# Rebalancing the input normalisation, the memory-weight splits and the preparation of the block-product operands between engines

A Trainium2 kernel in Tile, reviewed for correctness before it was run.

## The reference

~~~python
import math
import jax, jax.numpy as jnp
from jax import lax
import numpy as np
D_MODEL = 1024
BATCH = 1
SEQ = 1024
DEPTH = 1
DEC_BATCH = 8
DEC_SEQ = 1
PAST_LEN = 8192
PAGE_SIZE = 128
N_M_HEADS = 4
M_HEAD_DIM = D_MODEL // N_M_HEADS
M_WIDTH = N_M_HEADS * M_HEAD_DIM
CHUNK = 64
POOL_WINDOWS = (2, 4, 8, 16)
N_POOL_GROUPS = len(POOL_WINDOWS)
POOL_GROUP_DIM = D_MODEL // N_POOL_GROUPS
POOL_WIDTH = N_POOL_GROUPS * POOL_GROUP_DIM
POOL_BUF = max(POOL_WINDOWS) - 1
N_MEM = 256
N_X_HEADS = 4
X_HEAD_DIM = D_MODEL // N_X_HEADS
X_WIDTH = N_X_HEADS * X_HEAD_DIM
D_FF = ((8 * D_MODEL // 3 + 127) // 128) * 128
CONV_WIDTH = 3
N_BRANCH = 3
ALPHA = (2.0 * DEPTH) ** 0.25
BETA = (8.0 * DEPTH) ** -0.25
LN_EPS = 1e-5
NEG = -1e30
IN_SPLITS = (M_WIDTH, M_WIDTH, M_WIDTH, M_WIDTH, N_M_HEADS, N_M_HEADS, POOL_WIDTH, X_WIDTH, N_BRANCH * D_MODEL)
IN_WIDTH = sum(IN_SPLITS)
IN_OFFSETS = tuple(int(v) for v in np.cumsum(IN_SPLITS)[:-1])
F_GATE_OFF = 4 * M_WIDTH + N_M_HEADS
kernel_name = "hybrid_mlstm_pool_memxattn_step"
def layer_norm(x, g, b):
    xf = x.astype(jnp.float32)
    mu = jnp.mean(xf, axis=-1, keepdims=True)
    var = jnp.mean(jnp.square(xf - mu), axis=-1, keepdims=True)
    return ((xf - mu) * lax.rsqrt(var + LN_EPS) * g.astype(jnp.float32) + b.astype(jnp.float32)).astype(x.dtype)
def mlstm_chunkwise(q, k, v, ig, lf, C0, n0, m0):
    B, L, H, Dk = q.shape
    f32 = jnp.float32
    Lc = min(CHUNK, L)
    nc = -(-L // Lc)
    pad = nc * Lc - L
    q = q.astype(f32)
    k = k.astype(f32) * (Dk ** -0.5)
    v = v.astype(f32)
    ig = ig.astype(f32)
    lf = lf.astype(f32)
    if pad:
        p4 = ((0, 0), (0, pad), (0, 0), (0, 0))
        p3 = ((0, 0), (0, pad), (0, 0))
        q, k, v = jnp.pad(q, p4), jnp.pad(k, p4), jnp.pad(v, p4)
        ig = jnp.pad(ig, p3, constant_values=NEG)
        lf = jnp.pad(lf, p3)
    def to_chunks(t):
        return jnp.moveaxis(t.reshape((B, nc, Lc) + t.shape[2:]), 1, 0)
    causal = jnp.tril(jnp.ones((Lc, Lc), dtype=bool))[None, :, :, None]
    def step(carry, inp):
        C, n, m = carry
        qc, kc, vc, ic, fc = inp
        b = jnp.cumsum(fc, axis=1)
        a = ic - b
        mt = b + jnp.maximum(m[:, None, :], lax.cummax(a, axis=1))
        inter = jnp.exp(m[:, None, :] + b - mt)
        logd = a[:, None, :, :] + b[:, :, None, :] - mt[:, :, None, :]
        dmat = jnp.exp(jnp.where(causal, logd, NEG))
        s = jnp.einsum('bthd,bshd->btsh', qc, kc) * dmat
        num = jnp.einsum('btsh,bshd->bthd', s, vc) + inter[..., None] * jnp.einsum('bthd,bhde->bthe', qc, C)
        den = jnp.sum(s, axis=2) + inter * jnp.einsum('bthd,bhd->bth', qc, n)
        h = num / jnp.maximum(jnp.abs(den), jnp.exp(-mt))[..., None]
        mL = mt[:, -1]
        bL = b[:, -1]
        ws = jnp.exp(a + bL[:, None] - mL[:, None])
        decay = jnp.exp(m + bL - mL)
        kw = kc * ws[..., None]
        C_new = decay[..., None, None] * C + jnp.einsum('bshd,bshe->bhde', kw, vc)
        n_new = decay[..., None] * n + jnp.sum(kw, axis=1)
        return (C_new, n_new, mL), h
    (C, n, m), h = lax.scan(step, (C0.astype(f32), n0.astype(f32), m0.astype(f32)),
                            tuple(to_chunks(t) for t in (q, k, v, ig, lf)))
    h = jnp.moveaxis(h, 0, 1).reshape(B, nc * Lc, H, Dk)[:, :L]
    return h, C, n, m
def pool_mix(u, buf, pos0, w_pool, pool_scale):
    B, L, _ = u.shape
    P = POOL_BUF
    ext = jnp.concatenate([buf.astype(u.dtype), u], axis=1)
    extf = ext.astype(jnp.float32)
    cs = jnp.concatenate([jnp.zeros((B, 1, POOL_WIDTH), jnp.float32), jnp.cumsum(extf, axis=1)], axis=1)
    pos = pos0 + jnp.arange(L, dtype=jnp.int32)
    outs = []
    for g, w in enumerate(POOL_WINDOWS):
        lo, hi = g * POOL_GROUP_DIM, (g + 1) * POOL_GROUP_DIM
        wsum = cs[:, P + 1:P + 1 + L, lo:hi] - cs[:, P + 1 - w:P + 1 - w + L, lo:hi]
        cnt = jnp.minimum(w, pos + 1).astype(jnp.float32)[None, :, None]
        outs.append(wsum / cnt - extf[:, P:, lo:hi])
    d = jnp.stack(outs, axis=2).astype(u.dtype)
    y = jnp.einsum('blgc,gce->blge', d, w_pool).reshape(B, L, POOL_WIDTH) * pool_scale
    return y, ext[:, -P:]
def mem_kv(mem, w_kv):
    B = mem.shape[0]
    kv = (mem @ w_kv).reshape(B, N_MEM, 2, N_X_HEADS, X_HEAD_DIM)
    return kv[:, :, 0], kv[:, :, 1]
def mem_xattn(xq, mk, mv, w_x_out):
    B, L, _ = xq.shape
    q = xq.reshape(B, L, N_X_HEADS, X_HEAD_DIM).astype(jnp.float32)
    s = jnp.einsum('blhd,bmhd->bhlm', q, mk.astype(jnp.float32)) * (X_HEAD_DIM ** -0.5)
    p = jax.nn.softmax(s, axis=-1)
    o = jnp.einsum('bhlm,bmhd->blhd', p, mv.astype(jnp.float32)).astype(xq.dtype)
    return o.reshape(B, L, X_WIDTH) @ w_x_out
def conv_ffn(x, buf, w_up, conv_w, conv_b, w_down):
    L = x.shape[1]
    hup = x @ w_up
    ext = jnp.concatenate([buf.astype(hup.dtype), hup], axis=1)
    c = ext[:, 0:L] * conv_w[0] + ext[:, 1:L + 1] * conv_w[1] + ext[:, 2:L + 2] * conv_w[2] + conv_b
    a, b = jnp.split(c, 2, axis=-1)
    return (jax.nn.gelu(a) * b) @ w_down, ext[:, -(CONV_WIDTH - 1):]
def trunk_layer(x, mk, mv, C0, n0, m0, pbuf, cbuf, pos0,
                w_in, b_in, mh_g, w_m_out, w_pool, pool_scale, w_x_out, w_o,
                ln1_g, ln1_b, w_up, conv_w, conv_b, w_down, ln2_g, ln2_b):
    B, L, _ = x.shape
    proj = x @ w_in + b_in
    q, k, v, o, ig, fg, u, xq, gates = jnp.split(proj, IN_OFFSETS, axis=-1)
    hs = lambda t: t.reshape(B, L, N_M_HEADS, M_HEAD_DIM)
    lf = jax.nn.log_sigmoid(fg.astype(jnp.float32))
    ht, C, n, m = mlstm_chunkwise(hs(q), hs(k), hs(v), ig, lf, C0, n0, m0)
    hc = jax.nn.sigmoid(hs(o).astype(jnp.float32)) * ht
    mu = jnp.mean(hc, axis=-1, keepdims=True)
    var = jnp.mean(jnp.square(hc - mu), axis=-1, keepdims=True)
    hn = (hc - mu) * lax.rsqrt(var + LN_EPS) * mh_g.reshape(N_M_HEADS, M_HEAD_DIM).astype(jnp.float32)
    y_m = hn.reshape(B, L, M_WIDTH).astype(x.dtype) @ w_m_out
    y_p, pbuf_new = pool_mix(u, pbuf, pos0, w_pool, pool_scale)
    y_x = mem_xattn(xq, mk, mv, w_x_out)
    g = jax.nn.sigmoid(gates.reshape(B, L, N_BRANCH, D_MODEL))
    mix = (g[:, :, 0] * y_m + g[:, :, 1] * y_p + g[:, :, 2] * y_x) @ w_o
    x = layer_norm(ALPHA * x + mix, ln1_g, ln1_b)
    f, cbuf_new = conv_ffn(x, cbuf, w_up, conv_w, conv_b, w_down)
    x = layer_norm(ALPHA * x + f, ln2_g, ln2_b)
    return (x, C.astype(C0.dtype), n.astype(n0.dtype), m.astype(m0.dtype),
            pbuf_new.astype(pbuf.dtype), cbuf_new.astype(cbuf.dtype))
def setup_inputs(seed: int = 0) -> dict:
    key = jax.random.key(seed)
    ks = iter(jax.random.split(key, 40))
    def nrm(shape, scale):
        return scale * jax.random.normal(next(ks), shape, jnp.float32)
    d = {}
    d['x_prompt'] = nrm((BATCH, SEQ, D_MODEL), 1.0)
    d['mem_prompt'] = nrm((BATCH, N_MEM, D_MODEL), 1.0)
    d['x_sample'] = nrm((DEC_BATCH, DEC_SEQ, D_MODEL), 1.0)
    d['cache_mem_k'] = nrm((DEPTH, DEC_BATCH, N_MEM, N_X_HEADS, X_HEAD_DIM), 1.0)
    d['cache_mem_v'] = nrm((DEPTH, DEC_BATCH, N_MEM, N_X_HEADS, X_HEAD_DIM), 1.0)
    d['state_C'] = nrm((DEPTH, DEC_BATCH, N_M_HEADS, M_HEAD_DIM, M_HEAD_DIM), 1.0)
    d['state_n'] = nrm((DEPTH, DEC_BATCH, N_M_HEADS, M_HEAD_DIM), 1.0)
    d['state_m'] = nrm((DEPTH, DEC_BATCH, N_M_HEADS), 1.0)
    d['state_pool'] = nrm((DEPTH, DEC_BATCH, POOL_BUF, POOL_WIDTH), 1.0)
    d['state_conv'] = nrm((DEPTH, DEC_BATCH, CONV_WIDTH - 1, 2 * D_FF), 1.0)
    d['ln_in_g'] = 1.0 + nrm((D_MODEL,), 0.02)
    d['ln_in_b'] = nrm((D_MODEL,), 0.02)
    d['w_in'] = nrm((DEPTH, D_MODEL, IN_WIDTH), D_MODEL ** -0.5)
    b_in = nrm((DEPTH, IN_WIDTH), 0.02)
    d['b_in'] = b_in.at[:, F_GATE_OFF:F_GATE_OFF + N_M_HEADS].add(jnp.linspace(3.0, 6.0, N_M_HEADS))
    d['mh_g'] = 1.0 + nrm((DEPTH, M_WIDTH), 0.02)
    d['w_m_out'] = nrm((DEPTH, M_WIDTH, D_MODEL), M_WIDTH ** -0.5)
    d['w_pool'] = nrm((DEPTH, N_POOL_GROUPS, POOL_GROUP_DIM, POOL_GROUP_DIM), POOL_GROUP_DIM ** -0.5)
    d['pool_scale'] = 1.0 + nrm((DEPTH, POOL_WIDTH), 0.02)
    d['w_mem_kv'] = nrm((DEPTH, D_MODEL, 2 * X_WIDTH), D_MODEL ** -0.5)
    d['w_x_out'] = nrm((DEPTH, X_WIDTH, D_MODEL), X_WIDTH ** -0.5)
    d['w_o'] = nrm((DEPTH, D_MODEL, D_MODEL), BETA * D_MODEL ** -0.5)
    d['ln1_g'] = 1.0 + nrm((DEPTH, D_MODEL), 0.02)
    d['ln1_b'] = nrm((DEPTH, D_MODEL), 0.02)
    d['w_up'] = nrm((DEPTH, D_MODEL, 2 * D_FF), D_MODEL ** -0.5)
    d['conv_w'] = nrm((DEPTH, CONV_WIDTH, 2 * D_FF), CONV_WIDTH ** -0.5)
    d['conv_b'] = nrm((DEPTH, 2 * D_FF), 0.02)
    d['w_down'] = nrm((DEPTH, D_FF, D_MODEL), BETA * D_FF ** -0.5)
    d['ln2_g'] = 1.0 + nrm((DEPTH, D_MODEL), 0.02)
    d['ln2_b'] = nrm((DEPTH, D_MODEL), 0.02)
    return d
def reference(x_prompt, mem_prompt, x_sample, cache_mem_k, cache_mem_v, state_C, state_n, state_m,
              state_pool, state_conv, ln_in_g, ln_in_b, w_in, b_in, mh_g, w_m_out, w_pool, pool_scale,
              w_mem_kv, w_x_out, w_o, ln1_g, ln1_b, w_up, conv_w, conv_b, w_down, ln2_g, ln2_b):
    dt = x_prompt.dtype
    xp = layer_norm(x_prompt, ln_in_g, ln_in_b)
    xs = layer_norm(x_sample, ln_in_g, ln_in_b)
    pC, pn, pm, ppool, pconv, pmk, pmv = [], [], [], [], [], [], []
    sC, sn, sm, spool, sconv = [], [], [], [], []
    for l in range(DEPTH):
        w = (w_in[l], b_in[l], mh_g[l], w_m_out[l], w_pool[l], pool_scale[l], w_x_out[l], w_o[l],
             ln1_g[l], ln1_b[l], w_up[l], conv_w[l], conv_b[l], w_down[l], ln2_g[l], ln2_b[l])
        mk, mv = mem_kv(mem_prompt, w_mem_kv[l])
        xp, C1, n1, m1, pb1, cb1 = trunk_layer(
            xp, mk, mv,
            jnp.zeros((BATCH, N_M_HEADS, M_HEAD_DIM, M_HEAD_DIM), dt),
            jnp.zeros((BATCH, N_M_HEADS, M_HEAD_DIM), dt),
            jnp.zeros((BATCH, N_M_HEADS), dt),
            jnp.zeros((BATCH, POOL_BUF, POOL_WIDTH), dt),
            jnp.zeros((BATCH, CONV_WIDTH - 1, 2 * D_FF), dt),
            0, *w)
        pC.append(C1); pn.append(n1); pm.append(m1); ppool.append(pb1); pconv.append(cb1)
        pmk.append(mk); pmv.append(mv)
        xs, C2, n2, m2, pb2, cb2 = trunk_layer(
            xs, cache_mem_k[l], cache_mem_v[l], state_C[l], state_n[l], state_m[l],
            state_pool[l], state_conv[l], PAST_LEN, *w)
        sC.append(C2); sn.append(n2); sm.append(m2); spool.append(pb2); sconv.append(cb2)
    return (xp, xs,
            jnp.stack(pC), jnp.stack(pn), jnp.stack(pm), jnp.stack(ppool), jnp.stack(pconv),
            jnp.stack(pmk), jnp.stack(pmv),
            jnp.stack(sC), jnp.stack(sn), jnp.stack(sm), jnp.stack(spool), jnp.stack(sconv))
_first_inputs = setup_inputs
def setup_inputs(seed=0):
    import zlib
    import numpy as np
    out = dict(_first_inputs(seed))
    spreads = {}
    factors = {'cache_mem_k': 2.745,
     'mh_g': 8.0,
     'pool_scale': 8.0,
     'ln1_b': 2.706,
     'conv_b': 6.21,
     'ln2_g': 3.122,
     'ln2_b': 2.739}
    for name, (base, spread) in spreads.items():
        noise = np.random.default_rng([zlib.crc32(name.encode()), seed]).standard_normal(out[name].shape)
        drawn = base * np.exp(spread * noise) if base else spread * noise
        out[name] = __import__('jax').numpy.asarray(drawn.astype(out[name].dtype))
    for name, factor in factors.items():
        out[name] = (out[name] * factor).astype(out[name].dtype)
    return out
_narrow_inputs = setup_inputs
def setup_inputs(seed=0):
    out = dict(_narrow_inputs(seed))
    wider = {'mh_g': 4.34, 'pool_scale': 4.98, 'ln2_g': 3.52, 'ln2_b': 3.51}
    for name, times in wider.items():
        mean = out[name].mean()
        out[name] = (mean + times * (out[name] - mean)).astype(out[name].dtype)
    return out
_drawn_inputs = setup_inputs
def setup_inputs(seed=0):
    import zlib
    import numpy as np
    out = dict(_drawn_inputs(seed))
    spreads = {}
    factors = {}
    for name, (base, spread) in spreads.items():
        noise = np.random.default_rng([zlib.crc32(name.encode()), seed]).standard_normal(out[name].shape)
        drawn = base * np.exp(spread * noise) if base else spread * noise
        out[name] = __import__('jax').numpy.asarray(drawn.astype(out[name].dtype))
    for name, factor in factors.items():
        out[name] = (out[name] * factor).astype(out[name].dtype)
    return out
~~~

## The kernel before

This version passed the check below.

Parts that the change does not touch are left out, as marked.

~~~python
from contextlib import ExitStack
import concourse.bass as bass
import concourse.tile as tile
from concourse import mybir
from concourse.masks import make_identity
from concourse._compat import with_exitstack
F32 = mybir.dt.float32
F32R = mybir.dt.float32r
AF = mybir.ActivationFunctionType
OP = mybir.AluOpType
AX = mybir.AxisListType
D = 1024
T = 1024
NS = 8
TT = T + NS
ALPHA = 2.0 ** 0.25
EPS = 1e-5
FF = 2816
NFF = FF // 128
OFF_G, OFF_U, OFF_XQ, OFF_GATE = 4096, 4104, 5128, 6152
PASSES = (((640, 392), (8, 5, 6, 7)), ((256, 384), (2, 3, 4)), ((0, 256), (0, 1)))
CHUNKS = ((0, 384), (384, 384), (768, 264))
NH = 21
NW = 3
NEG = -1e30
NSTD = 3
SEQ = (1, 2, 6, 7, 5, 3, 4)
HB, HT = 258, 516
NWF = 12
EARLY = 4
PARTS = 2
SHARE = 0.1
AGE = 2.0
GRAIN = 0.6
# ... lines 35 to 72 left out
class Split:
    def __init__(self, src, nk, w):
        self.src, self.nk, self.w, self.raw, self.hi, self.pool, self.tile = src, nk, w, None, None, False, None
        self.early = False
class Unit:
# ... lines 78 to 84 left out
def tile_hybrid_step(ctx: ExitStack, tc: tile.TileContext, x_prompt, mem_prompt, x_sample, cache_mem_k,
# ... lines 86 to 92 left out
    cp = ctx.enter_context(tc.tile_pool(name="consts", bufs=1))
    xp = ctx.enter_context(tc.tile_pool(name="xT", bufs=1))
    wp = ctx.enter_context(tc.tile_pool(name="weights", bufs=8, side="right"))
    sp = ctx.enter_context(tc.tile_pool(name="small", bufs=4))
    early = ExitStack()
    hp = early.enter_context(tc.tile_pool(name="rows", bufs=NH))
    pp = ctx.enter_context(tc.tile_pool(name="psum", bufs=1, space=bass.MemoryType.PSUM))
    dp = ctx.enter_context(tc.tile_pool(name="scratch", bufs=1, space=bass.MemoryType.DRAM))
# ... lines 101 to 104 left out
    def H(s, dt=F32):
        return hp.tile([128, TT], dt, tag="h", name=nm(s))
    def PS(s="ps"):
        return pp.tile([128, 512], F32, tag="s", bufs=5, name=nm(s))
    def DR(s, shape):
        return dp.tile(shape, F32, tag=nm(s), name=nm(s))
    def raw_f(t):
        return t.bitcast(F32)
    side = Side(2)
    ident = cp.tile([128, 128], F32, name="ident")
    make_identity(nc, ident)
    cmask = cp.tile([128, 128], F32, name="cmask")
# ... lines 117 to 119 left out
    warm = cp.tile([128, 1], F32, name="warm")
    nc.scalar.activation(warm, ident[:, 0:1], AF.Copy)
    wz = cp.tile([128, 128], mybir.dt.bfloat16, name="wz")
    nc.vector.memset(wz, 0.0)
# ... lines 124 to 128 left out
    xhi = xp.tile([128, 8, TT], F32R, name="xhi")
    xlo = xp.tile([128, 8, TT], F32R, name="xlo")
    units = []
    def weight_tile(s, tag, bufs, dt):
        t = wp.tile([128, 1024], dt, tag="w", name=nm(tag)) if s.tile is None else s.tile(dt)
        return t[:, :s.nk * s.w].rearrange("p (k c) -> p k c", k=s.nk)
    def load(s):
        t = H("raw")[:, :1024] if s.early else wp.tile([128, 1024], F32, tag="w", name=nm("raw"))
        s.raw = t[:, :s.nk * s.w].rearrange("p (k c) -> p k c", k=s.nk)
        nc.sync.dma_start(s.raw, s.src)
    def split_part(s, k):
# ... lines 140 to 143 left out
        ks = slice(k * n, (k + 1) * n)
        nc.scalar.activation(s.hi[:, ks], s.raw[:, ks], AF.Copy)
        (nc.gpsimd if s.pool else nc.vector).tensor_sub(s.lo[:, ks], s.raw[:, ks], raw_f(s.hi[:, ks]))
    def run_units(first_loads):
        order, last_use = [], {}
# ... lines 149 to 153 left out
        here = {}
        split = part = free = 0
        clock = last = space = 0.0
        def load_more(first=0):
            while len(here) < len(order):
                n = len(here)
                s = order[n]
                if n < first or n < min(split + 2, free + NW + 1) or s.early and n < split + EARLY:
                    load(s)
                    here[n] = clock
                else:
                    break
        def tick(us, force=False):
            nonlocal split, part, clock, last
            clock += us
            if split not in here or not (split < free + NW or order[split].tile):
# ... lines 170 to 172 left out
            last = clock
            split_part(order[split], part)
            part += 1
            if part == PARTS:
                split, part = split + 1, 0
                load_more()
        load_more(first_loads)
        dense = 0
        for i, u in enumerate(units):
# ... lines 182 to 191 left out
            for c0, n in u.chunks:
# ... lines 193 to 197 left out
                p = PS("pd") if wide else pp.tile([128, 512], F32, tag="d", bufs=3, name=nm("pd"))
# ... lines 199 to 237 left out
    rowsA = hp.tile([128, 128], F32, tag="h", name="rowsA")
# ... lines 239 to 242 left out
    for i in range(2):
        nc.sync.dma_start(memr[i][:, :D], mem_prompt[0, i * 128:(i + 1) * 128, :])
    xt = {}
    def load_x(i):
        xt[i] = H(f"x{i}")
        if i < 8:
            nc.sync.dma_start(xt[i][:, :D], x_prompt[0, i * 128:(i + 1) * 128, :])
        else:
            nc.sync.dma_start(xt[i][:NS, :D], x_sample[:, 0, :])
    def load_rows():
        for dst, src, n in ((0, b_in[0, :4096], 32), (32, b_in[0, OFF_U:], 40), (72, mh_g[0], 8),
# ... lines 254 to 256 left out
    def load_rest():
        for s in "BC":
            rows[s] = hp.tile([128, 128], F32, tag="h", name=f"rows{s}")
# ... lines 260 to 266 left out
    bg = cp.tile([64, 1], F32, name="bg")
    wg = cp.tile([128, 8, 8], F32, name="wg")
    m0 = cp.tile([4, NS], F32, name="m0")
    colA = cp.tile([128, 120], F32, name="colA")
    colB = cp.tile([128, 176], F32, name="colB")
    kbias = cp.tile([128, 8], F32, name="kbias")
# ... lines 273 to 285 left out
    half = cp.tile([128, 1], F32, name="half")
    nc.vector.memset(half, -0.5)
    def ln_stats(parts, n):
        st = sp.tile([128, 2, 6], F32, name=nm("st"), tag="st")
        for i, p in enumerate(parts):
            nc.vector.bn_stats(st[:n, i, :], p)
        return mean_dev(st, len(parts), n)
    def mean_dev(st, parts, n):
        mv = sp.tile([128, 2], F32, name=nm("mv"), tag="mv")
        nc.vector.bn_aggr(mv[:n], st[:n, :parts, :])
        rs = sp.tile([128, 1], F32, name=nm("rs"), tag="rs")
        nc.vector.tensor_scalar_add(rs[:n], mv[:n, 1:2], EPS)
        nc.gpsimd.tensor_tensor(out=rs[:n], in0=rs[:n], in1=half[:n], op=OP.pow)
        return mv, rs
    def normalise(out, src, mv, rs, n):
        nc.vector.tensor_scalar(out, src, mv[:n, 0:1], rs[:n], op0=OP.subtract, op1=OP.mult)
    def minus_mean(mv, rs, n):
        nb = sp.tile([128, 1], F32, name=nm("nb"), tag="nb")
        nc.vector.scalar_tensor_tensor(nb[:n], mv[:n, 0:1], -1.0, rs[:n], op0=OP.mult, op1=OP.mult)
        return nb
    def to_features(rows, c0, n, g0, b0, wait, per=1, spill=None):
        for f in range(8):
            p = PS()
            for j, (t, m) in enumerate(rows):
                nc.tensor.transpose(p[:, j * 128:j * 128 + m], t[:m, f * 128:(f + 1) * 128], ident[:m, :m])
            tmp = cur[0].tile([128, 392], F32, tag="tmp", bufs=6 if b0 == LIB else 3, name=nm("tmp"))
            nc.scalar.activation(tmp[:, :n], p[:, :n], AF.Identity, bias=colA[:, b0 + f:b0 + f + 1],
                                 scale=colA[:, g0 + f:g0 + f + 1])
            if spill:
                (nc.sync if b0 == LIB else nc.scalar).dma_start(spill[f][:, c0:c0 + n], tmp[:, :n])
            if b0 == LIB:
                nc.scalar.activation(xhi[:, f, c0:c0 + n], tmp[:, :n], AF.Copy)
            else:
                nc.vector.tensor_copy(xhi[:, f, c0:c0 + n], tmp[:, :n])
            nc.vector.tensor_sub(xlo[:, f, c0:c0 + n], tmp[:, :n], raw_f(xhi[:, f, c0:c0 + n]))
            if f % per == per - 1:
                yield wait * per
    def rows_of(t):
        return 128 if t < 8 else NS
    def g_rows_in():
        st = {}
        for i in range(10):
            if i < 9:
                m = rows_of(i)
                st[i] = ln_stats([xt[i][:m, :512], xt[i][:m, 512:D]], m)
            if i:
                m = rows_of(i - 1)
                normalise(xt[i - 1][:m, :D], xt[i - 1][:m, :D], *st[i - 1], m)
                ready.append(i - 1)
            yield 2.8
    x0D = [DR(f"x0D{f}", [128, TT]) for f in range(8)]
    def g_ln_in():
        for c, (c0, n) in enumerate(CHUNKS):
            tiles = (3 * c, 3 * c + 1, 3 * c + 2)
            while tiles[-1] not in ready:
                yield 1.0
            yield 4.0
            yield from to_features([(xt.pop(i), rows_of(i)) for i in tiles], c0, n, LIG, LIB, 1.0,
                                   spill=x0D)
            ready.append(f"in{c}")
    ready = []
    def wait_for(what):
        while what not in ready:
            side.advance(0.5)
    ph = ExitStack()
    cur = [ph.enter_context(tc.tile_pool(name="phase0", bufs=2))]
    def next_phase(name):
        flush()
        ph.close()
        cur[0] = ph.enter_context(tc.tile_pool(name=name, bufs=2))
    def GX(s, bufs=4):
        return cur[0].tile([128, TT], F32, tag="gx", bufs=bufs, name=nm(s))
    def K1(p=128, w=256, dt=F32):
        return cur[0].tile([128, 258], dt, tag="k1", bufs=9, name=nm("k1"))[:p, :w]
    memT = [[H(f"memT{i}{p}", F32R)[:, :1024].rearrange("p (k c) -> p k c", k=4) for i in range(2)]
            for p in "hl"]
    def mem_transposes():
        for k in range(8):
            p = PS()
            for i in range(2):
                nc.tensor.transpose(p[:, i * 128:(i + 1) * 128], memr[i][:, k * 128:(k + 1) * 128], ident)
            a, b = memT[0][k // 4][:, k % 4, :], memT[1][k // 4][:, k % 4, :]
            nc.scalar.activation(a, p[:, :256], AF.Copy)
            nc.vector.tensor_sub(b, p[:, :256], raw_f(a))
    def mov_mem(k, c0, n):
        return memT[0][k // 4][:, k % 4, c0:c0 + n], memT[1][k // 4][:, k % 4, c0:c0 + n]
    ktD = [DR(f"ktD{h}", [128, 2, 256]) for h in range(4)]
    vD = [DR(f"vD{h}", [128, 2, 256]) for h in range(4)]
    kvT, kvH = {}, {}
    def kv_unit(j, split, col):
        f = j % 8
        def evac(ci, c0, n, p):
            if j % 4 == 0:
                kvH[j // 4] = H("kvT")
            t = kvT[j] = kvH[j // 4][:, (j % 4) * 256:(j % 4 + 1) * 256]
            nc.scalar.activation(t, p[:, :256], AF.Copy)
        return Unit(split, col, 8, mov_mem, evac, chunks=((0, 256),))
    def g_kv_rows():
        for w in range(2):
            rows = [H("kvr") for _ in range(2)]
            for f in range(8):
                q = PS()
                t = kvT[8 * w + f]
                for i in range(2):
                    nc.tensor.transpose(q[:, i * 128:(i + 1) * 128], t[:, i * 128:(i + 1) * 128], ident)
                for i in range(2):
                    nc.vector.tensor_copy(rows[i][:, f * 128:(f + 1) * 128], q[:, i * 128:(i + 1) * 128])
                if not w:
                    nc.sync.dma_start(ktD[f // 2][:, f % 2, :], t)
                yield 2.0
            for i in range(2):
                dst = (p_mem_k, p_mem_v)[w]
                nc.sync.dma_start(dst[0, 0, i * 128:(i + 1) * 128].rearrange("m h d -> m (h d)"), rows[i][:, :D])
            if w:
                for h in range(4):
                    for i in range(2):
                        nc.sync.dma_start(vD[h][:, i, :], rows[i][:, h * 256:(h + 1) * 256])
    for j, (s, c) in enumerate(weight_pairs(w_mem_kv[0], 0, 2048)):
        u = kv_unit(j, s, c)
        s.pool = j > 1
        s.early = True
        if j == 0:
            def first():
                for i in range(3):
                    load_x(i)
                load_rows()
                mem_transposes()
            u.before = first
        if j == 1:
            def second():
                load_x(3)
                load_x(4)
                side.add(0, "rows_in", g_rows_in())
            u.before = second
        if j == 3:
            u.before = lambda: (load_x(5), make_cols(), side.add(1, "ln_in", g_ln_in()))
        if 4 <= j <= 6:
            u.before = lambda i=j + 2: load_x(i)
        if j == 8:
            u.before = load_rest
        if j == 14:
            u.before = lambda: (gate_prepare(), make_conv_cols())
        units.append(u)
    RT = cp.tile([128, 8, 4, 4], F32, name="RT")
    dec = cp.tile([128, 4, 8], F32, name="dec")
    decS = cp.tile([128, 32], F32, name="decS")
    wsS = cp.tile([128, 32], F32, name="wsS")
    scol = cp.tile([32, 3], F32, name="scol")
    sD = DR("sD", [3, 32])
    smpT = cp.tile([128, 4, 2, 32], F32, name="smpT")
    gate_rows = {}
    bmD = DR("bmD", [4, T])
    class GateSplit:
        lo = None
    def gate_prepare():
        w = H("gatew", F32R)[:, :800].rearrange("p (k c) -> p k c", k=8)
        GateSplit.hi = w
        nc.vector.memset(raw_f(w), 0.0)
        for i, o in ((0, 0), (4, 32)):
            nc.vector.tensor_copy(w[:, :, o:o + 4], wg[:, :, i:i + 4])
            nc.vector.tensor_sub(w[:, :, 64 + o:68 + o], wg[:, :, i:i + 4], raw_f(w[:, :, o:o + 4]))
        gate_rows["i"], gate_rows["f"] = H("gi"), H("gf")
    def gate_evac(ci, c0, n, p):
        nc.scalar.activation(gate_rows["i"][0:4, c0:c0 + n], p[0:4, :n], AF.Identity, bias=bg[0:4])
        nc.scalar.activation(gate_rows["f"][0:4, c0:c0 + n], p[32:36, :n], AF.Identity, bias=bg[32:36])
        for w, o in (("i", 64), ("f", 96)):
            g = gate_rows[w][0:4, c0:c0 + n]
# ... lines 453 to 455 left out
    def g_gates():
        gi, gf = gate_rows["i"][0:4], gate_rows["f"][0:4]
        e, u, t = H("ge")[0:4], H("gu")[0:4], H("gt")[0:4]
        R = H("R")
        nc.gpsimd.memset(R, 0.0)
        nc.vector.scalar_tensor_tensor(t, gf, -1.0, gf, op0=OP.mult, op1=OP.max)
        yield 2.0
        nc.scalar.activation(e, t, AF.Exp, scale=-1.0)
        yield 2.0
        nc.vector.tensor_scalar_add(u, e, 1.0)
# ... lines 466 to 468 left out
        nc.scalar.activation(e, u, AF.Ln)
        nc.scalar.activation(u, e, AF.Exp, scale=-1.0)
        yield 3.0
        nc.vector.tensor_mul(t, t, u)
# ... lines 473 to 490 left out
        yield 4.0
        nc.scalar.activation(R[32:36], mt, AF.Exp, scale=-1.0)
        t3 = lambda z: z[:, :T].rearrange("p (c t) -> p c t", t=128)
        arg = lf
# ... lines 495 to 531 left out
    def head_unit(h, what, kt, split, col):
        f = {"q": 0, "k": 8, "v": 16, "o": 24}[what] + 2 * h + kt
        qi = "qkvo".index(what)
        def evac(ci, c0, n, p):
# ... lines 536 to 538 left out
            if what == "q":
                nc.scalar.activation(t[:, c0:c0 + n], p[:, :n], AF.Identity, bias=bias_in(f))
            elif what == "k":
                nc.scalar.activation(t[:, c0:c0 + n], p[:, :n], AF.Identity, bias=kbias[:, f - 8:f - 7],
                                     scale=1.0 / 16.0)
            elif what == "v":
                nc.vector.tensor_scalar_add(t[:, c0:c0 + n], p[:, :n], bias_in(f))
            else:
                nc.scalar.activation(t[:, c0:c0 + n], p[:, :n], AF.Identity, bias=bias_in(f))
            if ci == 2 and what != "o":
                nc.gpsimd.tensor_copy(smpT[:, qi, kt, h * 8:(h + 1) * 8], t[:, T:])
# ... lines 550 to 555 left out
        return Unit(split, col, 8, mov_x, evac)
    def halves(hi, lo, src, scale=None):
        if scale is None:
            nc.scalar.activation(hi, src, AF.Copy)
            nc.vector.tensor_sub(lo, src, raw_f(hi))
        else:
            nc.scalar.activation(hi, src, AF.Copy, scale=scale)
            nc.vector.scalar_tensor_tensor(lo, src, scale, raw_f(hi), op0=OP.mult, op1=OP.subtract)
    def product(out, w, x, first=True, last=True):
        (wh, wl), (xh, xl) = w, x
        nc.tensor.matmul(out, lhsT=wh, rhs=xh, start=first, stop=False)
        nc.tensor.matmul(out, lhsT=wh, rhs=xl, start=False, stop=False)
        nc.tensor.matmul(out, lhsT=wl, rhs=xh, start=False, stop=last)
    def g_mlstm(h):
        Q, K, V, O = ([heads[h, w, k] for k in range(2)] for w in "qkvo")
        C1 = cur[0].tile([128, 2, 258], F32, tag="C1", bufs=1, name=nm("C1"))
        CH = H("CH", F32R)
# ... lines 573 to 577 left out
        yield 5.0
        st = {}
        def A(c):
            sl = slice(c * 128, (c + 1) * 128)
# ... lines 582 to 593 left out
            halves(*kw, p1[:, :256], RT[:, c, 2, h:h + 1])
            nc.gpsimd.memset(raw_f(v1[0][:, 256:258]), 1.0)
            nc.gpsimd.memset(raw_f(v1[1][:, 256:258]), 0.0)
            halves(v1[0][:, :256], v1[1][:, :256], p1[:, 256:512])
            dm = K1(w=128)
            nc.scalar.activation(dm, bm[:, sl], AF.Exp, bias=RT[:, c, 0, h:h + 1])
            nc.vector.tensor_mul(dm, p3[:, :128], dm)
            so = K1()
# ... lines 602 to 606 left out
            if c:
                for k in range(2):
                    t = K1(dt=F32R)
                    nc.vector.tensor_copy(t[:, :128], Q[k][:, sl])
                    nc.vector.tensor_sub(t[:, 128:], Q[k][:, sl], raw_f(t[:, :128]))
                    q2[0].append(t[:, :128])
                    q2[1].append(t[:, 128:])
            st[c] = kw, v1, so, sd, q2
        def B(c):
            kw, v1, so, sd, q2 = st[c]
            pn = PS()
            product(pn[:, :258], sd, v1)
# ... lines 619 to 632 left out
            if c:
                nc.scalar.activation(hc[:, :257], pn[:, :257], AF.Copy)
                nc.vector.scalar_tensor_tensor(hc[:, :257], pc[:, :257], RT[:, c, 3, h:h + 1], hc[:, :257],
                                               op0=OP.mult, op1=OP.add)
# ... lines 637 to 640 left out
            r = sp.tile([128, 1], F32, tag="r", name=nm("r"))
# ... lines 642 to 644 left out
            nc.vector.scalar_tensor_tensor(hc[:, :256], hc[:, :256], r, so, op0=OP.mult, op1=OP.mult)
            st[c] = hc, *ln_stats([hc[:, :256]], 128)
        def norm(c):
            hc, mv, rs = st[c]
            normalise(hc[:, :256], hc[:, :256], mv, rs, 128)
        def Cc(c):
            hc = st.pop(c)[0]
            p = PS()
            for k in range(2):
                nc.tensor.transpose(p[:, k * 128:(k + 1) * 128], hc[:, k * 128:(k + 1) * 128], ident)
            t = [cur[0].tile([128, 2, 128], F32R, tag="hn", bufs=2, name=nm("hh")) for _ in range(2)]
# ... lines 656 to 658 left out
            for i in range(2):
                nc.sync.dma_start(hnD[i][h, :, :, c * 128:(c + 1) * 128].rearrange("k p t -> p k t"), raw_f(t[i]))
        for c in range(9):
            if c < 8:
# ... lines 663 to 680 left out
    def g_sample_mlstm():
        yield 4.0
        sr = H("srows")[0:32, :1024].rearrange("p (q d) -> p q d", q=4)
        for q2 in range(2):
            p = PS()
            for q in range(2):
                for k in range(2):
                    nc.tensor.transpose(p[0:32, q * 256 + k * 128:q * 256 + (k + 1) * 128], smpT[:, 2 * q2 + q, k, :],
                                        ident)
            nc.scalar.activation(sr[:, 2 * q2:2 * q2 + 2], p[0:32, :].rearrange("p (q d) -> p q d", q=2), AF.Copy)
        vrow = DR("vrow", [32, 256])
        nc.sync.dma_start(vrow, sr[:, 2])
# ... lines 693 to 698 left out
        s1 = cp.tile([32, 4], F32, name="s1")
# ... lines 700 to 714 left out
        kwT = cp.tile([128, 2, 32], F32, name="kwT")
# ... lines 716 to 786 left out
        sh = cp.tile([128, 2, 2, 32], F32R, name="sh")
# ... lines 788 to 799 left out
    XQ, OT, KV = {}, {}, {}
# ... lines 801 to 812 left out
    def g_xattn(h):
        kv = KV.pop(h)
        KT, VT = ([t[:, x * 512:(x + 1) * 512].rearrange("p (q c) -> p q c", q=2) for x in range(2)]
                  for t in (H("KT", F32R), H("VT", F32R)))
        OT[h] = [[H(f"oT{h}{k}{p}", F32R) for p in "hl"] for k in range(2)]
        P = {}
# ... lines 819 to 832 left out
        def A(i):
# ... lines 834 to 837 left out
            s = sp.tile([128, 2], F32, tag="mx", name=nm("mx"))
# ... lines 839 to 879 left out
    Pm = cp.tile([128, 2, 2, 16], F32, name="Pm")
    def g_sample_xattn(h):
# ... lines 882 to 901 left out
        sc = sp.tile([128, 2, 8], F32, tag="sc", name=nm("sc"))
# ... lines 903 to 916 left out
        s = sp.tile([128, 2], F32, tag="mx", name=nm("mx"))
# ... lines 918 to 957 left out
    GD = [[DR(f"gD{b}{f}", [128, TT]) for f in range(8)] for b in range(3)]
# ... lines 959 to 961 left out
    def chunk_tile():
        return cur[0].tile([128, 384], F32, tag="ch", bufs=3, name=nm("ch"))
# ... lines 964 to 1037 left out
    HN = {}
# ... lines 1039 to 1065 left out
    sel = cp.tile([120, 4, 8], F32, name="sel")
    inv = cp.tile([128, 16], F32, name="inv")
    pws = cp.tile([128, 8, 8], F32, name="pws")
# ... lines 1069 to 1090 left out
    DT = {}
    MH_, ML_ = {}, {}
    def u_unit(f, split, col):
# ... lines 1094 to 1104 left out
        def pooled(u):
# ... lines 1106 to 1117 left out
            o = cur[0].tile([23, 128], F32, tag="pt", bufs=2, name=nm("pt"))
# ... lines 1119 to 1185 left out
    Z, ZT = {}, {}
# ... lines 1187 to 1189 left out
    def wo_unit(chunk, tiles, f, split, col):
        def ahead():
            c0, n = chunk
            t = X0[c0, f] = cur[0].tile([128, 392], F32, tag="xr", bufs=4, name=nm("xr"))
# ... lines 1194 to 1201 left out
    XN = {}
    x1D = [DR(f"x1D{f}", [128, TT]) for f in range(8)]
    def g_rows1(c0, tiles):
        st = {}
        for i in range(len(tiles) + 1):
            if i < len(tiles):
                t, m = tiles[i], rows_of(tiles[i])
                p = [PS(), PS()]
                for f in range(8):
                    nc.tensor.transpose(p[f // 4][:m, (f % 4) * 128:(f % 4 + 1) * 128], Z[c0, f][:, t * 128 - c0:t * 128 - c0 + m], ident)
                st[t] = p, *ln_stats([q[:m] for q in p], m)
                if t == tiles[-1]:
                    for d in (Z, ZT):
                        for key in [x for x in d if x[0] == c0]:
                            d.pop(key)
            if i:
                t, m = tiles[i - 1], rows_of(tiles[i - 1])
                p, mv, rs = st.pop(t)
                XN[t] = cur[0].tile([128, D], F32, tag="xn", bufs=3, name=nm("xn"))
                nb = minus_mean(mv, rs, m)
                for h in range(2):
                    nc.scalar.activation(XN[t][:m, h * 512:(h + 1) * 512], p[h][:m], AF.Identity, bias=nb[:m],
                                         scale=rs[:m])
            if i == 3 and tiles[0] == 8:
                few_to_features(XN.pop(8))
            yield 2.6
    def few_to_features(rows):
# ... lines 1229 to 1231 left out
        tmp = cur[0].tile([128, 8, NS], F32, tag="zs", bufs=1, name="xs")
# ... lines 1233 to 1237 left out
        nc.vector.tensor_copy(xhi[:, :, T:], tmp)
        nc.vector.tensor_sub(xlo[:, :, T:], tmp, raw_f(xhi[:, :, T:]))
    def g_ln1(tiles):
        while tiles[-1] not in XN:
# ... lines 1242 to 1267 left out
    CA, TL = {}, {}
    stT = cp.tile([128, 44, 2, NS], F32, name="stT")
# ... lines 1270 to 1290 left out
    def g_conv(j, isb, rw):
        ft = j + NFF * isb
        if j % 2 == 0 and not isb:
            TL[j // 2] = sp.tile([128, 4, 10], F32, tag="tl", bufs=2, name=nm("tl"))
        tl = TL[j // 2]
        cc = R("cv")
        w0, w1 = colB[:, ft:ft + 1], colB[:, 44 + ft:45 + ft]
        nc.scalar.activation(cc, rw, AF.Identity, bias=colB[:, 132 + ft:133 + ft], scale=colB[:, 88 + ft:89 + ft])
        nc.scalar.activation(tl[:, 2 * isb + j % 2, :], rw[:, T - 2:], AF.Copy)
        yield
        steps = ((cc[:, 1:T], (rw[:, :T - 1], w1)), (cc[:, 2:T], (rw[:, :T - 2], w0)),
# ... lines 1302 to 1316 left out
    def kept_rows(j):
# ... lines 1318 to 1321 left out
        o = H("ot")[:10, :512]
        nc.scalar.activation(o, q[0:10, :], AF.Copy)
        for half in range(2):
            a = half * FF + (j - 1) * 128
            nc.sync.dma_start(p_conv[0, 0, :, a:a + 256], o[0:2, half * 256:(half + 1) * 256])
            nc.sync.dma_start(s_conv[0, :, 1, a:a + 256], o[2:10, half * 256:(half + 1) * 256])
    def up_unit(j, isb, split, col):
        box = {}
        def evac(ci, c0, n, p):
            if not box:
                box["n"] = 0
                box["r"] = R("hup")
            nc.scalar.activation(box["r"][:, c0:c0 + n], p[:, :n], AF.Copy)
            box["n"] += 1
            if box["n"] == 3:
# ... lines 1337 to 1350 left out
    TX = {}
    class Weights:
        def __init__(self, src, steps=(0,)):
            self.src, self.w, self.f, self.steps = src, {}, {}, steps
            self.sums, self.small = 0, False
    def wf_tile(n=512):
        return place["wf"].tile([128, HT], F32, tag="wf", name=nm("wf"))[:, :n]
# ... lines 1358 to 1368 left out
    def sum_weights(o, n):
        f, add = o.f, nc.vector.tensor_add
        while o.sums < n:
            if made["obj"] == made["load"]:
                return False
            if o.sums == 0:
                f[5] = wf_tile()
                add(f[5], f[21], f[4])
            elif o.sums == 1:
                f[6] = wf_tile()
                add(f[6], f[5], f[1])
            else:
                add(f[21], f[1], f[21])
                f[7] = f.pop(21)
            o.sums += 1
        return True
    def prepare():
# ... lines 1386 to 1399 left out
        if o.small:
            slot = None
            t = place["wf"].tile([128, HT], F32R, tag="wf", name=nm("whs"))
            hi, lo = t[:, :n], t[:, n:2 * n]
            made["hold"] += 1
        else:
            slot = slots.pop(0)
            t = wp.tile([128, 1024], F32R, tag="w", name=nm("whl")) if slot == "w" else H("whl", F32R)
            hi, lo = t[:, :n], t[:, 512:512 + n]
        nc.scalar.activation(hi, src, AF.Copy)
        nc.vector.tensor_sub(lo, src, raw_f(hi))
        o.w[key] = [x.rearrange("p (k c) -> p k c", c=128) for x in (hi, lo)] + [slot]
        for k in {6: (1,), 7: (7,), 5: (5,), 3: (2, 3, 6), 4: (4,), 0: (0,)}.get(key, ()):
# ... lines 1413 to 1429 left out
    def x_part(m, k, s):
        if m in (6, 7, 4):
            a, b = part(m, 0, k), part(m, 1, k)
            return a[:, s * HB:(s + 1) * HB], b[:, s * HB:(s + 1) * HB]
        kk, c0 = {1: (0, 0), 2: (4, 0), 3: (4, HT), 5: (0, HT)}[m]
        c0 += s * HB
        return xhi[:, kk + k, c0:c0 + HB], xlo[:, kk + k, c0:c0 + HB]
    def open_ffn():
        wait_for("ln11")
        ph.close()
        for name in ("wf", "st"):
            place[name] = ph.enter_context(tc.tile_pool(name=f"ffn_{name}", reuse_waits="tile",
                                                        bufs=NWF if name == "wf" else 2))
        slots[:] = ["x", "x"]
        made["live"] = 6
        side.add(0, "parts", g_parts())
        side.add(1, "first", g_first())
    N1 = []
    def part(m, p, k):
        return TX[m][p][k // 2][:, k % 2 * HT:(k % 2 + 1) * HT]
    def g_parts():
        TX.update({m: [[H("tx", F32R)] for _ in range(2)] for m in (6, 7, 4)})
        V = nc.vector
        quarters = {}
        def load_half(k, a):
            h = H("xq") if k % 2 else None
            for b in range(2):
                x = h[:, b * HT:(b + 1) * HT] if k % 2 else wf_tile(HT)
                nc.sync.dma_start(x, x1D[k + 4 * a][:, b * HT:(b + 1) * HT])
                quarters.setdefault(k, []).append(x)
        def load(k):
            load_half(k, 0)
            load_half(k, 1)
        def split(m, k, src):
            h, l = part(m, 0, k), part(m, 1, k)
            nc.scalar.activation(h, src, AF.Copy)
            V.tensor_sub(l, src, raw_f(h))
        load(0)
        load(1)
        yield 6.0
        load_weights()
        yield 3.0
        for k in range(4):
            x11, x12, x21, x22 = quarters.pop(k)
            if k == 2:
                for m in (6, 7, 4):
                    for p in range(2):
                        TX[m][p].append(H("tx", F32R))
            n1 = wf_tile(HT) if k % 2 else x12
            V.tensor_sub(x22, x22, x12)
            V.tensor_sub(n1, x11, x12)
            N1.append(n1)
            yield 1.0
            split(7, k, x22)
            V.scalar_tensor_tensor(x11, x22, -1.0, x11, op0=OP.mult, op1=OP.subtract)
            yield 1.2
            split(6, k, x11)
            if k == 0:
                load_half(2, 0)
            V.scalar_tensor_tensor(x21, x11, -1.0, x21, op0=OP.mult, op1=OP.subtract)
            yield 1.2
            split(4, k, x21)
            if k == 0:
                load_half(2, 1)
            elif k == 1:
                load(3)
            yield 1.2
        made["live"] -= 2
        load_weights()
    def last_part():
        k = last_part.k
        h, l = xhi[:, k, HT:], xlo[:, k, HT:]
        nc.scalar.activation(h, N1[k], AF.Copy)
        nc.vector.tensor_sub(l, N1[k], raw_f(h))
        made["live"] -= 1
        last_part.k += 1
    last_part.k = 0
    def g_first():
        yield 12.0
        n = 0
        while not made.get("open"):
            o = wq[0]
            if prepare():
                yield 1.5
            elif made["load"] and o.sums < 3 and sum_weights(o, o.sums + 1):
                yield 1.5
            else:
                load_weights()
                yield 1.0
    on(units[n0 + 5], "before", open_ffn)
    on(units[-2], "before", lambda: slots.extend("ww"))
    on(units[-1], "before", lambda: slots.extend("www"))
    class Pair:
        def __init__(self, j):
            self.j = j
            a, b = j * 128, FF + j * 128
            q = lambda k, c: w_up[0, k * 512:(k + 1) * 512, c:c + 128].rearrange("(k p) c -> p k c", p=128)
            a11, a12, a21, a22 = q(0, a), q(1, a), q(0, b), q(1, b)
            self.w = Weights({1: a11, 21: a21, 4: a22, 2: a12}, SEQ)
            self.out = None
            wq.append(self.w)
    def small(s):
        return place["st"].tile([128, HB], F32, tag=s, bufs=2 if s == "u2" else 1, name=nm(s))
    class Half:
# ... lines 1534 to 1541 left out
        def product(self, m):
# ... lines 1543 to 1545 left out
            if onto is None:
                self.bank[m] = pp.tile([128, 512], F32, tag="d", bufs=3, name=nm("pd")) if m == 1 else PS("pd")
# ... lines 1548 to 1556 left out
            if m in (1, 6, 5):
                t = small({1: "t1", 6: "u2", 5: "v"}[m])
                nc.scalar.activation(t, p, AF.Copy)
                setattr(self, f"s{m}", t)
            elif m == 2:
                nc.vector.tensor_add(self.rows(0)[:, self.c1], p, self.s1)
            elif m == 3:
                nc.scalar.activation(self.rows(0)[:, self.c2], p, AF.Copy)
            elif m == 4:
                nc.vector.scalar_tensor_tensor(self.rows(1)[:, self.c1], p, -1.0, self.s6, op0=OP.mult, op1=OP.subtract)
# ... lines 1567 to 1569 left out
    def conv_pair(j, out):
        if j % 2 == 0:
            TL[j // 2] = sp.tile([128, 4, 10], F32, tag="tl", bufs=2, name=nm("tl"))
        tl = TL[j // 2]
        c = {}
        def begin(i):
            ft = j + NFF * i
            c[i] = R("cv")
            nc.scalar.activation(c[i], out[i], AF.Identity, bias=colB[:, 132 + ft:133 + ft],
                                 scale=colB[:, 88 + ft:89 + ft])
            nc.scalar.activation(tl[:, 2 * i + j % 2, :], out[i][:, T - 2:], AF.Copy)
        def tap(i, far):
            ft = j + NFF * i
# ... lines 1583 to 1603 left out
    ORDER = ((1, 0), (2, 0), (3, 1), (6, 0), (4, 1), (7, 0), (5, 0))
# ... lines 1605 to 1635 left out
    GROUPS = ((0, 4), (4, 4), (8, 4), (12, 4), (16, 2), (18, 4))
# ... lines 1637 to 1645 left out
    def stage_split(gi, k, c0, c1):
        kk = (gi % 2) * 4 + k
        nc.scalar.activation(xhi[:, kk, c0:c1], stage[gi][k][:, c0:c1], AF.Copy)
        nc.vector.tensor_sub(xlo[:, kk, c0:c1], stage[gi][k][:, c0:c1], raw_f(xhi[:, kk, c0:c1]))
    piece = {}
    todo = [(k, b) for b in range(2) for k in range(4)]
    def early_stage(i, m):
# ... lines 1653 to 1658 left out
        def place_piece(k, b):
            c = slice(b * HT, (b + 1) * HT)
            nc.scalar.activation(xhi[:, k, c], piece[k, b], AF.Copy)
            nc.vector.tensor_sub(xlo[:, k, c], piece.pop((k, b)), raw_f(xhi[:, k, c]))
            made["live"] -= 1
        if i == 1:
# ... lines 1665 to 1704 left out
    def run_down(u):
# ... lines 1706 to 1711 left out
        for c0, n in u.chunks:
            if u.f == 0 and (u.gi or c0):
                wait_for(f"stage{u.gi}" if u.gi < 5 else f"stage5_{c0}")
            p = pp.tile([128, 512], F32, tag="d", bufs=3, name=nm("pd"))
# ... lines 1716 to 1749 left out
    LP = {}
    def ln2_half(t, h):
        m = rows_of(t)
        if h == 0:
            LP[t] = [PS(), PS()], sp.tile([128, 3, 6], F32, name=nm("st3"), tag="st3")
        p, st = LP[t][0][h], LP[t][1]
        for f in range(4):
            nc.tensor.transpose(p[:m, f * 128:(f + 1) * 128], Z2[4 * h + f][:, t * 128:t * 128 + m], ident)
        nc.vector.bn_stats(st[:m, h, :], p[:m])
    def ln2_some(t, f0, f1, i):
        p, st = LP[t][0][1], LP[t][1]
        for f in range(f0, f1):
            nc.tensor.transpose(p[:, (f - 4) * 128:(f - 3) * 128], Z2[f][:, t * 128:(t + 1) * 128], ident)
        nc.vector.bn_stats(st[:, i, :], p[:, (f0 - 4) * 128:(f1 - 4) * 128])
    def g_last():
        yield 0.5
# ... lines 1766 to 1768 left out
    def ln2_dev(t):
        m = rows_of(t)
        p, st = LP[t]
        mv, rs = mean_dev(st, 3 if t in PASSES[2][1] else 2, m)
        LP[t] = p, mv, rs
    def ln2_first(t):
# ... lines 1775 to 1780 left out
    def ln2_second(t, y):
        m = rows_of(t)
        p, mv, rs = LP[t]
        nb = minus_mean(mv, rs, m)
        nc.scalar.activation(y[:m, 512:D], p[1][:m], AF.Identity, bias=nb[:m], scale=rs[:m])
    def ln2_out(t, slow, y=None):
        m = rows_of(t)
        if y is None:
            y = R("y")
            nb = minus_mean(LP[t][1], LP[t][2], m)
            nc.scalar.activation(y[:m, 512:D], LP[t][0][1][:m], AF.Identity, bias=nb[:m], scale=LP[t][2][:m])
            nc.vector.scalar_tensor_tensor(y[:m, :512], LP[t][0][0][:m], LP[t][1][:m, 0:1], gb[0][:m, :512],
# ... lines 1793 to 1849 left out
_INS = ['x_prompt', 'mem_prompt', 'x_sample', 'cache_mem_k', 'cache_mem_v', 'state_C', 'state_n', 'state_m',
        'state_pool', 'state_conv', 'ln_in_g', 'ln_in_b', 'w_in', 'b_in', 'mh_g', 'w_m_out', 'w_pool', 'pool_scale',
        'w_mem_kv', 'w_x_out', 'w_o', 'ln1_g', 'ln1_b', 'w_up', 'conv_w', 'conv_b', 'w_down', 'ln2_g', 'ln2_b']
_OUTS = [(1, 1024, 1024), (8, 1, 1024), (1, 1, 4, 256, 256), (1, 1, 4, 256), (1, 1, 4), (1, 1, 15, 1024),
         (1, 1, 2, 5632), (1, 1, 256, 4, 256), (1, 1, 256, 4, 256), (1, 8, 4, 256, 256), (1, 8, 4, 256), (1, 8, 4),
         (1, 8, 15, 1024), (1, 8, 2, 5632)]
def kernel(**inputs):
# ... lines 1857 to 1862 left out
    for name in _INS:
        a = _np.ascontiguousarray(inputs[name])
        arrays[f"in_{name}_dram"] = a
        args.append(nc.dram_tensor(f"in_{name}_dram", a.shape, mybir.dt.from_np(a.dtype), kind="ExternalInput").ap())
    for i, shape in enumerate(_OUTS):
        args.append(nc.dram_tensor(f"out_{i}_dram", shape, F32, kind="ExternalOutput").ap())
# ... lines 1869 to 1873 left out
~~~

## The change

The change takes dependency stalls off the Vector engine. The eight sample rows are normalised on the Scalar engine through `minus_mean` and an Identity activation, and three more memory-weight splits form their low halves on the Vector engine instead of GpSimd. In `g_parts`, `split` becomes a three-step software pipeline. One call registers a sum, the next rounds it on the Scalar engine, and the one after subtracts on the Vector engine, so neither engine waits on the other's latest result.

~~~diff
--- before.py
+++ after.py
@@ -329,9 +329,14 @@
                 m = rows_of(i)
                 st[i] = ln_stats([xt[i][:m, :512], xt[i][:m, 512:D]], m)
             if i:
                 m = rows_of(i - 1)
-                normalise(xt[i - 1][:m, :D], xt[i - 1][:m, :D], *st[i - 1], m)
+                x = xt[i - 1][:m, :D]
+                if i < 9:
+                    normalise(x, x, *st[i - 1], m)
+                else:
+                    nb = minus_mean(*st[i - 1], m)
+                    nc.scalar.activation(x, x, AF.Identity, bias=nb[:m], scale=st[i - 1][1][:m])
                 ready.append(i - 1)
             yield 2.8
     x0D = [DR(f"x0D{f}", [128, TT]) for f in range(8)]
     def g_ln_in():
@@ -401,9 +406,9 @@
                     for i in range(2):
                         nc.sync.dma_start(vD[h][:, i, :], rows[i][:, h * 256:(h + 1) * 256])
     for j, (s, c) in enumerate(weight_pairs(w_mem_kv[0], 0, 2048)):
         u = kv_unit(j, s, c)
-        s.pool = j > 1
+        s.pool = j > 4
         s.early = True
         if j == 0:
             def first():
                 for i in range(3):
@@ -1459,12 +1464,16 @@
                 quarters.setdefault(k, []).append(x)
         def load(k):
             load_half(k, 0)
             load_half(k, 1)
-        def split(m, k, src):
-            h, l = part(m, 0, k), part(m, 1, k)
-            nc.scalar.activation(h, src, AF.Copy)
-            V.tensor_sub(l, src, raw_f(h))
+        first, second = [], []
+        def split(*sums):
+            for m, k, src in second:
+                V.tensor_sub(part(m, 1, k), src, raw_f(part(m, 0, k)))
+            for m, k, src in first:
+                nc.scalar.activation(part(m, 0, k), src, AF.Copy)
+            second[:] = first
+            first[:] = sums
         load(0)
         load(1)
         yield 6.0
         load_weights()
@@ -1478,23 +1487,25 @@
             n1 = wf_tile(HT) if k % 2 else x12
             V.tensor_sub(x22, x22, x12)
             V.tensor_sub(n1, x11, x12)
             N1.append(n1)
-            yield 1.0
-            split(7, k, x22)
+            split((7, k, x22))
+            yield 1.5
             V.scalar_tensor_tensor(x11, x22, -1.0, x11, op0=OP.mult, op1=OP.subtract)
-            yield 1.2
-            split(6, k, x11)
+            split((6, k, x11))
+            yield 1.5
             if k == 0:
                 load_half(2, 0)
             V.scalar_tensor_tensor(x21, x11, -1.0, x21, op0=OP.mult, op1=OP.subtract)
-            yield 1.2
-            split(4, k, x21)
+            split((4, k, x21))
             if k == 0:
                 load_half(2, 1)
             elif k == 1:
                 load(3)
-            yield 1.2
+            yield 1.5
+        split()
+        yield 0.8
+        split()
         made["live"] -= 2
         load_weights()
     def last_part():
         k = last_part.k
~~~

## The check

The check is the build for the chip, then a run in the instruction-level simulator with its race detector on. The run must end, and the outputs must be finite and agree with the reference within bounds. The ways it can end:

A. it passes
B. a data race: two accesses to the same memory (SBUF, PSUM or DRAM) that nothing orders, a PSUM bank conflict among them
C. a semaphore race: a wait that different increments can meet, or an increment or clear that is not ordered with a wait and can change what the wait sees
D. deadlock or hang: instructions wait on each other for ever, whether the build finds the cycle, the simulator stops, or the run times out
E. NaN or inf turns up in an output or on the way
F. wrong values: finite, but they differ from the reference by more than the check allows
G. a read of memory that was never written or still holds another tile's data, or an access out of bounds
H. the build refuses the kernel: no space, an operand or instruction that the hardware rules do not allow, or a check of the builder such as low-precision accumulation
I. the chip stops the program with an error

## The review, before the run

**Pipeline order in `g_parts`.** `split` first emits the subtractions in `second`, then the activations in `first`, then shifts the lists. The shift `second[:] = first` copies before `first[:] = sums` overwrites.
- The calls run 7, 6, 4 for each of four `k`, twelve in all.
- Call 3 emits sub(7,0) and act(6,0). Call 4 emits sub(6,0) and act(4,0). Call 5 emits sub(4,0) and act(7,1).
- After call 12, `second` holds (6,3) and `first` holds (4,3). The first empty `split()` emits sub(6,3) and act(4,3), and the second emits sub(4,3).
- All twelve pairs are therefore emitted once, each high half before its low half.

**Sources changed before a delayed read.** `x22` is final before it is registered, and later it is only read by the `x11` update. `x11` is registered after its own update and then only read. `x21` is registered after its update. The tuples hold the tile views, so rebinding the names at the next `k` does no harm. `N1` reuses `x12`, which is never a split source.

**Indices.** `part(m, p, k)` is evaluated late, but `k // 2` selects tile 0 for the pending `k = 1` items. The second set of `TX` tiles is appended before any `k = 2` item is emitted.

**Slots of tag `wf` (12).** This place deserves the least trust, because sources now live longer. `made["live"] = 6` budgets six slots for the sums.
- At `load_half(2, 1)` the reads of `x22(0)` have all been emitted, but sub(6,0) still holds `x11(0)`, and `x21(0)` waits for calls 4 and 5.
- Assuming the first weight load takes its four quarters, the count is 4 + 4 + 2 + 2 = 12, which fits.
- `n1` at `k = 1` is the thirteenth tile and takes the slot of `x22(0)`.
- The sums `f[5]` and `f[6]` are the fourteenth and fifteenth, and use the slots of `x11(0)` and `x21(0)`.
- If `load_weights`, whose body is not shown, filled two more slots, `n1` would wait for sub(4,0). Neither sub(6,0) nor sub(4,0) depends on `n1` or on the new loads, so they can be scheduled past it and no cycle closes.
- At `k = 3`, sub(7,2) has already been emitted, so `n1` takes the slot of `x22(2)`. `x11(2)`, `x21(2)` and four `N1` tiles make exactly six.
- `made["live"] -= 2` follows the drain.

**Slots of tag `h` (21).** `load(3)` now precedes the last reads of the `k = 1` tiles. Six `TX`, two old `xq`, two new `xq` and two `whl` make twelve. The second six `TX` tiles start at call 8, after sub(4,1) in the same call has ended the old `xq` tiles. The later peak of 12 + 2 + 2 is the same as before. The `whl` tiles that may come between `TX` first writes read weight quarters loaded earlier, so tag order closes no loop either.

**Consumers of `TX`.** The yields after the initial loads total 18.8 against 18.4. The first products, 1 and 2, read `xhi` and `xlo`, not `TX`. The guard before product 6 is not visible, but a 0.4 shift is small.

**Sample rows.** `range(10)` sends tiles 0 to 7 to `normalise` and only tile 8 to the activation. `minus_mean(*st[i - 1], m)` unpacks `mv, rs`, and `st[i - 1][1]` is `rs`. Bias and scale are [8, 1] and written. The result is x·rs − mean·rs, the formula `g_rows1` already uses. The Trainium skill's "ScalarE: Activation LUTs" page gives scale and bias as one fused multiply-add before the lookup, so accuracy is adequate. The in-place elementwise write is safe, and `ready.append` still follows it in the code. Tag `nb` already exists in `sp`, so no space is added.

**Weight splits.** `j > 4` changes only which engine performs the same fp32 subtraction, on the same tiles in the same order. Cross-engine ordering is generated from the accesses.

**PSUM, DRAM and semaphores.** No bank, matmul flag, DRAM address or hand-written wait is touched. Every delayed access is tracked, and a tile's release waits for all its accessors, which closes the race and stale-read suspicions.

Chances: A 93%, B 1%, C 0.5%, D 3%, E 0.5%, F 0.5%, G 1%, H 0.4%, I 0.1%.

Forecast: A.

## The result

The version deadlocked.

~~~text
DeadlockException: Deadlock detected!
Tile wf_2738_16434 (needed by I-16435, InstTensorTensor from kernel.py::1384) is waiting for a slot of tag 'wf' of pool 'ffn_wf' (bufs=12); all of that tag's slots are held by wf_2712_16279, wf_2713_16281, wf_2714_16283, wf_2724_16343, wf_2725_16345, wf_2726_16347, wf_2727_16349, wf_2732_16406, wf_2733_16408, wf_2734_16413, wf_2735_16415, wf_2736_16417.
Tile pd_2757_16586 (needed by I-16587, InstMatmult from kernel.py::208) is waiting for a slot of tag 'd' of pool 'psum' (bufs=3); all of that tag's slots are held by pd_2743_16459, pd_2748_16505, pd_2755_16548.
If the tiles on a line above must be live at the same time, raise bufs= for their tag or give some of them another tag.
  line 1880, in kernel: with _tile.TileContext(nc) as tc:
~~~

## The repair

A later version passed the same check. Against the failing version:

~~~diff
--- before.py
+++ after.py
@@ -1483,30 +1483,30 @@
             if k == 2:
                 for m in (6, 7, 4):
                     for p in range(2):
                         TX[m][p].append(H("tx", F32R))
             n1 = wf_tile(HT) if k % 2 else x12
             V.tensor_sub(x22, x22, x12)
             V.tensor_sub(n1, x11, x12)
             N1.append(n1)
             split((7, k, x22))
+            if k == 1:
+                load_half(2, 0)
             yield 1.5
             V.scalar_tensor_tensor(x11, x22, -1.0, x11, op0=OP.mult, op1=OP.subtract)
             split((6, k, x11))
             yield 1.5
-            if k == 0:
-                load_half(2, 0)
+            if k == 1:
+                load_half(2, 1)
+            elif k == 2:
+                load(3)
             V.scalar_tensor_tensor(x21, x11, -1.0, x21, op0=OP.mult, op1=OP.subtract)
             split((4, k, x21))
-            if k == 0:
-                load_half(2, 1)
-            elif k == 1:
-                load(3)
             yield 1.5
         split()
         yield 0.8
         split()
         made["live"] -= 2
         load_weights()
     def last_part():
         k = last_part.k
         h, l = xhi[:, k, HT:], xlo[:, k, HT:]
~~~

## Which parts matter

Each of these was run through the same check:

- only the part of the repair at lines 1492 to 1492 (from `yield 1.5`) of the failing version: was refused by the build ("ValueError: too many values to unpack (expected 4) /   line 212, in run_units: side.advance(us) /   line 55, in advance: wait = self.step(i)")
- only the part of the repair at lines 1496 to 1503 (from `if k == 0:`) of the failing version: was refused by the build ("ValueError: not enough values to unpack (expected 4, got 2) /   line 212, in run_units: side.advance(us) /   line 55, in advance: wait = self.step(i)")

## Why

**The fault.** The new `split` delays each subtraction by two calls, so the sources in `wf` stay live longer. The loads for `k = 2` stayed in trip `k = 0`. Twelve slots no longer suffice in code order.

**The waiter.** Counting from the marker "lines 1358 to 1368 left out" and adding the first hunk's five lines, line 1384 is `add(f[6], f[5], f[1])`. I-16435 is therefore the add that first writes `f[6]`, tile wf_2738.

**The holders.** The numbers in the tile names give these groups:
- wf_2712, 2713 and 2714 are `x11`, `x12` and `x21` of `k = 0`. The missing 2715 is `x22`, whose last read, sub(7,0), is emitted before `load_half(2, 1)`.
- wf_2724 to 2727 are the four weight quarters.
- wf_2732/2733 and 2734/2735 are the two halves of `load_half(2, ·)`. The gap from 16408 to 16413 fits one DMA, the `x21` update, one subtraction and one activation.
- wf_2736 must be `f[5]`, because I-16435 reads it and one tag is first written in code order.

The sum is 3 + 4 + 4 + 1 = 12, and `f[6]` is the thirteenth.

**Code order.** `n1` of `k = 1` is a `wf` tile that lives on in `N1`. It is not among the holders, so its first write comes after I-16435. sub(6,0), the last read of `x11(0)`, is emitted by the `split((7, k, x22))` after that `n1`. act(4,0) follows in the same call, and sub(4,0), the last read of `x21(0)`, comes one call later. `x12(0)` is `N1[0]` and stays.

So the waiter comes first in code, and the accesses that would free a slot come behind it. The add waits for the release of `x11(0)` or `x21(0)`, and those releases did not come.

In the passing version, rounding and subtraction were emitted together. At the end of trip 0 only `x12(0)` and the four new tiles remained, and `n1` made six. That matches `made["live"] = 6` against `NWF = 12`, though the lines that use this budget are left out. The failing version holds seven there.

The second message line looks like a consequence: its tiles are numbered after `f[6]`, and its matmul at line 208 lies in `run_units`. The evacuations of those banks are the activations in `up_unit`'s `evac`.

**The repair.** `load_half(2, 0)` now follows the call that emits sub(6,0), and `load_half(2, 1)` follows the call that emits sub(4,0).
- After the first load, `x12(0)`, `x21(0)`, `n1` and two new tiles make five.
- After the second, `x12(0)`, `n1` and four new tiles make six.
- At `k = 3`, two `N1` tiles, `x11(2)`, `x12(2)`, `x21(2)` and the new `n1` make six again.

Six plus four quarters, `f[5]` and `f[6]` is twelve. This removes the cause and keeps the pipeline.

The two parts run alone do not rank the lines. Each leaves trip 2 with the wrong number of quarters, which the unpacking refuses. Moving `load(3)` to `k == 2` affects tag `h`, which the message does not name. Whether it is needed is not run. The sample-row normalisation and `s.pool = j > 4` stay in the passing version, so they do not cause the fault by themselves.

**Not settled.** The evidence does not show what kept sub(6,0) from being scheduled ahead of the waiting add. It is the first write of a `tx` tile, so it must take its turn in tag `h`. Which `h` tile, if any, stood before it is not visible, and the message names no waiter of tag `h`.

## On a chip

The deadlock was found while the kernel was being built, so no program existed that could harm a chip. This rests on the tool message, which is raised at `with _tile.TileContext(nc) as tc:`; nothing shown says what a hand-scheduled version would do.

## The review in hindsight

The review named the right tag, `wf`, and counted the first twelve slots correctly. It then put `n1` thirteenth and `f[5]`, `f[6]` fourteenth and fifteenth, using "the slots of `x11(0)` and `x21(0)`". That order was assumed. `g_first` runs beside `g_parts` and may emit its sums between two trips, and the holder list shows that `f[5]` and `f[6]` came before `n1`.

The step that closed the suspicion treated a waiting `n1`: sub(6,0) and sub(4,0) "can be scheduled past it and no cycle closes". It checked that they do not depend on `n1` or on the new loads. The run did not bear out the same argument for a waiting `f[6]`: `x11(0)` and `x21(0)` still held their slots. The review's sentence on tag `h` and `whl` is neither confirmed nor refuted, since the message names no waiter of that tag.

A count in code order needed no scheduling argument. At the end of trip 0 the pending list still holds `x11(0)` and `x21(0)`, so `x11`, `x12`, `x21` and four new tiles make seven against `made["live"] = 6`. Four quarters and two sums then make thirteen of twelve. The review applied the six-slot limit only at `k = 3`.

## What to carry to other kernels

When work on a tile is delayed by a software pipeline, recount each tag's live tiles in code order: a tile counts until its last access has been emitted. Move the loads that reuse those slots behind the delayed accesses. If another generator shares the tag, assume its allocations fall at the worst yield. Do not rely on a releasing instruction being scheduled past the waiter; besides its data inputs, check whether it also makes the first write of a tile in another tag.
